# A change to a kernel

A Trainium2 kernel in Tile. Each change is traced through the code before it is run; then its result is given, and at the end why.

## The inputs

From the reference program:

~~~python
D_MODEL = 1024
BATCH = 1
SEQ = 1024
DEPTH = 1
N_MEM = 256
A_HEADS = 4
A_HEAD_DIM = 64
A_V_DIM = 2 * A_HEAD_DIM
B_GROUPS = ((128, 1), (512, 4), (2048, 16))
B_HEADS_PER_GROUP = 4
B_HEAD_DIM = 128
C_HEADS = 4
C_HEAD_DIM = 128
N_BRANCHES = 3
BRANCH_WIDTH = 512
D_FF = -(-8 * D_MODEL // (3 * 256)) * 256
Q_BLOCK = 128
EPS = 1e-6
ALIBI_MAX_BIAS = 8.0
A_QK_COLS = A_HEADS * 2 * A_HEAD_DIM
A_V_COLS = A_HEADS * A_V_DIM
B_COLS = len(B_GROUPS) * B_HEADS_PER_GROUP * B_HEAD_DIM
C_Q_COLS = C_HEADS * C_HEAD_DIM
IN_SIZES = (A_QK_COLS, A_QK_COLS, A_V_COLS, B_COLS, B_COLS, B_COLS, C_Q_COLS)
D_IN = sum(IN_SIZES)
DEPTH_2 = 2
MEM_LEN = 256
HEAD_DIM = 64
N_MIX_HEADS = D_MODEL // HEAD_DIM
N_MEM_HEADS = 4
N_TOK_HEADS = N_MIX_HEADS - N_MEM_HEADS
TOK_WIDTH = N_TOK_HEADS * HEAD_DIM
MEM_WIDTH = N_MEM_HEADS * HEAD_DIM
MIX_WIDTH = TOK_WIDTH + MEM_WIDTH
Q_LORA = 384
KV_LORA = 256
QK_NOPE = 64
QK_ROPE = 32
V_DIM = HEAD_DIM
QK_DIM = QK_NOPE + QK_ROPE
CONV_W = 4
def setup_inputs(seed=0):
    out = dict(first_inputs(seed))
    for name, value in second_inputs(seed + 1).items():
        if name != "x":
            out[name + "_2"] = value
    return out
def setup_inputs(seed=0):
    import zlib
    import numpy as np
    out = dict(_drawn_inputs(seed))
    spreads = {}
    factors = {'norm_mix': 3.367,
     'b_gate': 8.0,
     'a_q_norm': 5.952,
     'a_k_norm': 6.366,
     'a_lambda_k1': 8.0,
     'a_lambda_q2': 8.0,
     'a_subln': 6.578,
     'b_q_norm': 8.0,
     'b_k_norm': 8.0,
     'mem_norm': 8.0,
     'c_q_norm': 8.0,
     'c_k_norm': 8.0,
     'norm_ffn': 3.95,
     'mem_2': 3.108,
     'mla_q_norm_2': 8.0,
     'mla_w_uq_2': 2.713,
     'mla_kv_norm_2': 8.0,
     'lru_conv_b_2': 6.271,
     'lru_b_rgate_2': 64.0,
     'lru_b_igate_2': 64.0,
     'w_mem_kv_2': 2.995,
     'ln_g_2': 3.972,
     'ln_b_2': 3.506}
    for name, (base, spread) in spreads.items():
        noise = np.random.default_rng([zlib.crc32(name.encode()), seed]).standard_normal(out[name].shape)
        drawn = base * np.exp(spread * noise) if base else spread * noise
        out[name] = __import__('jax').numpy.asarray(drawn.astype(out[name].dtype))
    for name, factor in factors.items():
        out[name] = (out[name] * factor).astype(out[name].dtype)
    return out
~~~

## The kernel

This version passes the check below. Parts that the changes do not touch are left out, as marked.

~~~python
import math
from contextlib import contextmanager
from itertools import chain, islice
import concourse.bass as bass
import concourse.tile as tile
from concourse import mybir
from concourse.masks import make_identity
F32 = mybir.dt.float32
F32R = mybir.dt.float32r
F16 = mybir.dt.float16
I32 = mybir.dt.int32
AF = mybir.ActivationFunctionType
ALU = mybir.AluOpType
AX = mybir.AxisListType
PSUM = bass.MemoryType.PSUM
DRAM = bass.MemoryType.DRAM
P = 128
T = 1024
D = 1024
NTB = T // P
DFF = 2816
EPS = 1e-6
ALPHA = 4.0 ** 0.25
LAMBDA_INIT = 0.8 - 0.6 * math.exp(-0.3 * 0)
SLOPES_A = [2.0 ** (-8.0 * i / 4) for i in range(1, 5)]
SLOPES_B = [2.0 ** (-8.0 * i / 12) for i in range(1, 13)]
DILATION = [1, 4, 16]
MASKED = -(2.0 ** 100)
INV_FREQ = [
    float.fromhex(s)
    for s in (
        "0x1.0000000000000p+0", "0x1.1feb340000000p-1", "0x1.43d1360000000p-2", "0x1.6c310e0000000p-3",
        "0x1.99999a0000000p-4", "0x1.ccab860000000p-5", "0x1.030dc40000000p-5", "0x1.235a720000000p-6",
        "0x1.47ae140000000p-7", "0x1.7089380000000p-8", "0x1.9e7c6e0000000p-9", "0x1.d22a500000000p-10",
        "0x1.0624de0000000p-10", "0x1.26d42c0000000p-11", "0x1.4b96be0000000p-12", "0x1.74eea60000000p-13",
    )
]
def two_pi_parts(n, bits):
    from fractions import Fraction
    two_pi = Fraction(6283185307179586476925286766559005768394, 10 ** 39)
    parts = []
    for i in range(n):
        e = math.floor(math.log2(float(two_pi)))
        q = Fraction(2) ** (e - bits + 1)
        v = (two_pi // q) * q if i < n - 1 else Fraction(float(two_pi))
        parts.append(float(v))
        two_pi -= v
    return parts
class Kernel:
    def __init__(self, tc, ins, out):
        self.tc, self.nc, self.I, self.out = tc, tc.nc, ins, out
        self.n = 0
    BASE = {"wr": 2, "wh": 4, "wl": 4, "st1": 10, "st2": 8, "st4": 8, "st8": 4, "st8i": 1, "st12": 2, "lw": 1}
    PHASES = [
        {"pa": 9, "pe": 6, "px": 2, "hl": 2, "nm": 2, "sq": 2, "oa": 1, "bb": 1, "bst": 3, "bcs": 2, "gt": 2, "ev": 3},
        {"pa": 9, "pe": 8, "px": 4, "nm": 2, "sq": 1, "ev": 4},
        {"ct": 10, "u": 4, "hl": 8, "nm": 2, "ev": 2, "rp": 1, "kr": 2},
        {"pb": 8, "e": 2, "u": 4, "hl": 3, "nm": 2, "ev": 2, "av": 1},
        {"pb": 7, "u": 8, "gb": 2, "hl": 2, "nm": 4, "ev": 3, "bns": 2, "av": 1},
    ]
    BANKS = [
        {"mm": 3, "sc": 2, "tr": 2, "pv": 1},
        {"mm": 6, "tr": 2},
        {"mm": 5, "tr": 2, "pv": 1},
        {"mm": 1, "sc": 2, "tr": 2, "pv": 1},
        {"mm": 3, "sc": 1, "tr": 2, "pv": 1},
    ]
    @contextmanager
    def phase(self, i):
        with self.tc.tile_pool(name=f"p{i}", bufs=1) as self.work, self.tc.tile_pool(
            name=f"ps{i}", bufs=1, space=PSUM
        ) as self.psp:
            self.bufs, self.banks = self.PHASES[i], self.BANKS[i]
            yield
    def name(self, s):
        self.n += 1
        return f"{s}{self.n}"
    def sb(self, tag, shape, dtype=F32):
        pool, bufs = (self.base, self.BASE) if tag in self.BASE else (self.work, self.bufs)
        return pool.tile(list(shape), dtype, name=self.name(tag), tag=tag, bufs=bufs[tag])
    def pa(self, shape=(P, 1024), dtype=F32):
        return self.sb("pa", shape, dtype)
    def pb(self, shape=(P, 1024), dtype=F32):
        return self.sb("pb", shape, dtype)
    def pe(self, shape=(P, 1024), dtype=F32):
        return self.sb("pe", shape, dtype)
    def px(self, shape=(P, 1024), dtype=F32):
        return self.sb("px", shape, dtype)
    def hl(self):
        t = self.sb("hl", (P, 2, 512), F32R)
        return t, t[:, 0, :], t[:, 1, :]
    def ev(self, shape=(P, 512), dtype=F32):
        return self.sb("ev", shape, dtype)
    def t2(self, name):
        return self.tp.tile([P, 4, 512], F32R, name=self.name(name), tag="t2", bufs=8)
    def st(self, n):
        return self.sb(f"st{n}", (P, n))
    def ps(self, tag):
        return self.psp.tile([P, 512], F32, name=self.name(tag), tag=tag, bufs=self.banks[tag])
    def ps2(self, tag):
        return self.psp.tile([P, 1024], F32, name=self.name(tag), tag=tag, bufs=self.banks[tag])
    def scratch(self, shape, s="scr"):
        nm = self.name(s)
        return self.dram.tile(list(shape), F32, name=nm, tag=nm)
    def dma(self, out, in_):
        self.nc.sync.dma_start(out=out, in_=in_)
    def split(self, h, l, src, scale=None):
        nc = self.nc
        if scale is None:
            nc.scalar.copy(h, src)
            nc.vector.tensor_sub(l, src, h.bitcast(F32))
        else:
            nc.scalar.activation(out=h, in_=src, func=AF.Copy, scale=scale)
            nc.vector.scalar_tensor_tensor(
                out=l, in0=src, scalar=scale, in1=h.bitcast(F32), op0=ALU.mult, op1=ALU.subtract
            )
    def weights(self, parts, a, b, eng=None):
        n = a * b
        ts = [self.sb(tag, (P, 1024), dt) for tag, dt in (("wr", F32), ("wh", F32R), ("wl", F32R))]
        raw, hi, lo = [t[:, :n].rearrange("p (a b) -> p a b", a=a) for t in ts]
        for dst, src in parts:
            self.dma(dst(raw), src)
        self.nc.scalar.copy(ts[1][:, :n], ts[0][:, :n])
        (eng or self.weight_lo).tensor_tensor(
            out=ts[2][:, :n], in0=ts[0][:, :n], in1=ts[1][:, :n].bitcast(F32), op=ALU.subtract
        )
        return hi, lo
    def slab(self, w, c0, n=128):
        k = w.shape[0] // P
        h, l = self.weights([(lambda t: t, w.rearrange("(k p) m -> p k m", p=P)[:, :, c0:c0 + n])], k, n)
        return [(h[:, i, :], l[:, i, :]) for i in range(k)]
    def pieces(self, w, c0, n, eng=None):
        k = w.shape[0] // P
        out = []
        for i in range(0, k, 2):
            m = min(2, k - i)
            src = w[i * P:(i + m) * P, c0:c0 + n].rearrange("(k p) m -> p k m", p=P)
            h, l = self.weights([(lambda t: t, src)], m, n, eng)
            out += [(h[:, j, :], l[:, j, :]) for j in range(m)]
        return out
    def mm3(self, out, pairs):
        terms = [t for (ah, al), (bh, bl) in pairs for t in ((ah, bh), (ah, bl), (al, bh))]
        self.mmf(out, terms)
    def mmw(self, out, pairs, side, first):
        if not first:
            return self.mm3(out, pairs)
        head, tail = [], []
        for (ah, al), (bh, bl) in pairs:
            head += [(ah, bh), (al, bh) if side else (ah, bl)]
            tail.append((ah, bl) if side else (al, bh))
        self.mmf(out, head + tail)
    def mmf(self, out, pairs, stop=True):
        n = len(pairs)
        for i, (a, b) in enumerate(pairs):
            self.nc.tensor.matmul(out, lhsT=a, rhs=b, start=(i == 0), stop=(stop and i == n - 1))
    def rstd(self, ss, n, d):
        nc = self.nc
        r = self.st(n)
        nc.gpsimd.tensor_scalar(r, ss, 1.0 / d, EPS, op0=ALU.mult, op1=ALU.add)
        nc.gpsimd.tensor_tensor(out=r, in0=r, in1=self.neghalf.to_broadcast([P, n]), op=ALU.pow)
        return r
    def row_rstd(self, x, d):
        ss = self.st(2)
        for i in range(2):
            junk = self.sb("sq", (P, 512))
            self.nc.scalar.activation(
                out=junk[:, :d // 2], in_=x[:, i * d // 2:(i + 1) * d // 2], func=AF.Square, accum_out=ss[:, i:i + 1]
            )
        s1 = self.st(1)
        self.nc.gpsimd.tensor_tensor(out=s1, in0=ss[:, 0:1], in1=ss[:, 1:2], op=ALU.add)
        return self.rstd(s1, 1, d)
    def transpose4(self, srcs, rows=P):
        ps = self.ps("tr")
        for j, s in enumerate(srcs):
            self.nc.tensor.transpose(ps[:rows, j * P:(j + 1) * P], s, self.ident)
        return ps
    def to_fm(self, src, dst, tb):
        for half in range(2):
            ps = self.transpose4([src[:, (half * 4 + j) * P:(half * 4 + j + 1) * P] for j in range(4)])
            v = ps.rearrange("p (c t) -> p c t", c=4)
            h, l = dst(half, tb)
            self.split(h, l, v)
    def constants(self):
        nc, c, I = self.nc, self.cst, self.I
        self.ident = c.tile([P, P], F32, name="ident")
        make_identity(nc, self.ident)
        self.neghalf = c.tile([P, 1], F32, name="neghalf")
        nc.gpsimd.memset(self.neghalf, -0.5)
        self.base_e = c.tile([P, 1], F32, name="base_e")
        nc.gpsimd.memset(self.base_e, math.e)
        self.ident_r = c.tile([P, P], F32R, name="ident_r")
# ... lines 192 to 197 left out
        self.mask_r = c.tile([P, P], F32R, name="mask_r")
        nc.vector.tensor_copy(self.mask_r, m)
    def small_constants(self):
        nc, c, I = self.nc, self.cst, self.I
# ... lines 202 to 211 left out
        self.neglam = c.tile([P, 1], F32, name="neglam")
        nc.vector.tensor_sub(self.neglam, ex[:, 1:2], ex[:, 0:1])
        nc.vector.tensor_scalar(self.neglam, self.neglam, LAMBDA_INIT, None, op0=ALU.subtract)
        g = c.tile([P, 6], F32, name="gains")
# ... lines 216 to 220 left out
        self.gk = c.tile([P, 3], F32, name="gk")
# ... lines 222 to 226 left out
        self.g_sub = c.tile([P, 1], F32, name="g_sub")
        self.dma(self.g_sub, I["a_subln"].rearrange("o d -> d o"))
        nc.vector.tensor_scalar(self.g_sub, self.g_sub, 1.0 - LAMBDA_INIT, None, op0=ALU.mult)
        self.hb_gate = c.tile([P, 24], F32, name="hb_gate")
        self.dma(self.hb_gate, I["b_gate"].rearrange("o (c p) -> p (o c)", p=P))
        nc.vector.tensor_scalar(self.hb_gate, self.hb_gate, 0.5, None, op0=ALU.mult)
        self.gains_mla = c.tile([P, 5], F32, name="gains_mla")
        self.dma(self.gains_mla[:, 0:3], I["mla_q_norm_2"].rearrange("o (c p) -> p (o c)", p=P))
        self.dma(self.gains_mla[:, 3:5], I["mla_kv_norm_2"].rearrange("o (c p) -> p (o c)", p=P))
    def rope_tables(self):
        nc, c = self.nc, self.cst
        self.cos = c.tile([P, NTB, 16], F32, name="cos")
        self.sin2 = c.tile([P, NTB, 2, 16], F32, name="sin2")
# ... lines 240 to 266 left out
        out = self.sb("nm", (P, 512))
# ... lines 268 to 287 left out
        nc, I = self.nc, self.I
# ... lines 289 to 296 left out
                ps = self.ps("mm")
# ... lines 298 to 309 left out
    def mem_kv_2(self):
        I = self.I
# ... lines 312 to 315 left out
        for layer in range(2):
# ... lines 317 to 319 left out
                ps = self.ps("mm")
# ... lines 321 to 329 left out
                ps = self.ps("mm")
# ... lines 331 to 335 left out
    def make_hT(self):
        nc, I = self.nc, self.I
        self.hT = [self.tp.tile([P, 4, T], F32R, name=self.name("hT"), tag="t4", bufs=4) for _ in range(4)]
        gain = self.pa()
        for tb in range(NTB):
# ... lines 341 to 352 left out
    def hT_lhs(self, k, tb, g):
        out = []
        for t in (self.hT[k // 4], self.hT[2 + k // 4]):
            t = t[:, k % 4, :]
            if g == 0:
                out.append(t[:, tb * P:(tb + 1) * P])
            elif g == 1:
                r, j = tb // 2, tb % 2
                out.append(t.rearrange("p (i r) -> p r i", r=4)[:, r, j * P:(j + 1) * P])
            else:
                out.append(t.rearrange("p (i r) -> p r i", r=8)[:, tb, :])
        return tuple(out)
    def hT_rhs(self, k, th):
        return tuple(t[:, k % 4, th * 512:(th + 1) * 512] for t in (self.hT[k // 4], self.hT[2 + k // 4]))
    def in_proj(self, c0, g, evac, w=None):
        w = w or self.pieces(self.I["w_in"][0], c0, 512)
        for tb in range(NTB):
            ps = self.ps("mm")
            self.mmw(ps, [(self.hT_lhs(k, tb, g), w[k]) for k in range(8)], 1, tb == 0)
            evac(tb, ps)
    def gates(self):
        nc, I = self.nc, self.I
        self.gate_s = [[self.scratch([P, 512], "gate") for _ in range(2)] for _ in range(24)]
        for c in range(24):
            w = self.slab(I["w_gate"][0], c * P)
            for th in range(2):
                ps = self.ps("mm")
                self.mmw(ps, [(w[k], self.hT_rhs(k, th)) for k in range(8)], 0, th == 0)
                t = self.sb("gt", (P, 512))
                nc.scalar.activation(out=t, in_=ps, func=AF.Tanh, scale=0.5, bias=self.hb_gate[:, c:c + 1])
                self.dma(self.gate_s[c][th], t)
            yield
    def evac_qk(self, dst, nh, hd, scale):
        def f(tb, ps):
            n = self.head_norm(ps, nh, hd)
            tp = self.transpose4([n[:, j * P:(j + 1) * P] for j in range(4)])
            t, h, l = self.hl()
            self.split(h, l, tp, scale=scale)
            for i in range(2):
                self.dma(
                    dst[:, i, :, tb * P:(tb + 1) * P].rearrange("h p t -> p h t"),
                    t[:, i, :].bitcast(F32).rearrange("p (h t) -> p h t", h=4),
                )
        return f
    def evac_v(self, dst):
        def f(tb, ps):
            t = self.ev()
            self.nc.vector.tensor_copy(t, ps)
            self.dma(dst[tb * P:(tb + 1) * P, :], t)
        return f
    def proj_a(self, w0):
        self.aq = self.scratch([4, 2, P, T], "aq")
        self.ak = self.scratch([4, 2, P, T], "ak")
        self.av = self.scratch([T, 512], "av")
        self.in_proj(0, 0, self.evac_qk(self.aq, 8, 64, None), w0)
        self.in_proj(512, 0, self.evac_qk(self.ak, 8, 64, self.gk[:, 0:1]))
        self.in_proj(1024, 0, self.evac_v(self.av))
# ... lines 410 to 486 left out
                on = self.sb("nm", (P, 4, P))
# ... lines 488 to 491 left out
    def store_out(self, branch, chunk, th, src, scale):
        t, h, l = self.hl()
        self.split(h, l, src, scale=scale)
        self.dma(self.outT[branch][th][:, :, chunk, :], t.bitcast(F32))
    def proj_c(self):
        self.cq = self.scratch([4, 2, P, T], "cq")
        self.in_proj(6144, 0, self.evac_qk(self.cq, 4, 128, None))
    def softmax_rows(self, tiles, e, scale):
        nc = self.nc
        nm, l, r = self.st(4), self.st(4), self.st(4)
        n = 4 // len(tiles)
        for i, ps in enumerate(tiles):
# ... lines 504 to 551 left out
            def f(tb, ps):
                n = self.head_norm(ps, 4, 128)
                tp = self.transpose4([n[:, j * P:(j + 1) * P] for j in range(4)])
                t = self.ev()
                if scale is None:
                    self.nc.scalar.copy(t, tp)
                else:
                    self.nc.scalar.activation(out=t, in_=tp, func=AF.Copy, scale=scale)
                self.dma(
                    dst[:, :, tb * P:(tb + 1) * P].rearrange("h p t -> p h t"), t.rearrange("p (h t) -> p h t", h=4)
                )
# ... lines 563 to 574 left out
        pattern, base = [([[0, 1], [1, 256]], -64), ([[-128, 2], [1, 256]], 0), ([[0, 1], [1, 128]], 0)][g]
# ... lines 576 to 588 left out
    def token_rows(self, ap, g, th):
        if g == 0:
            return ap[th * 512:(th + 1) * 512, :].rearrange("(t p) c -> p t c", p=P)
        if g == 1:
            return ap.rearrange("(j p r) c -> p r j c", p=P, r=4)[:, 2 * th:2 * th + 2]
        return ap.rearrange("(p r) c -> p r c", r=8)[:, 4 * th:4 * th + 4]
# ... lines 595 to 666 left out
                o = self.sb("ev", (P, 4, P))
# ... lines 668 to 675 left out
        for th in range(2):
# ... lines 677 to 685 left out
        for tb in range(NTB):
# ... lines 687 to 727 left out
        nc, I = self.nc, self.I
        gain = self.pa()
        self.dma(gain, I["norm_ffn"][0:1, :].to_broadcast([P, D]))
        self.h2T, self.x1 = [], []
        for th in range(2):
# ... lines 733 to 750 left out
                    ps = self.ps("mm")
# ... lines 752 to 756 left out
                        acc = self.sb("nm", (P, 512))
# ... lines 758 to 771 left out
                    ps = self.ps("mm")
# ... lines 773 to 783 left out
    def fm_rhs(self, x, k, th):
        t = x[th]
        return t[k // 4][:, k % 4, :], t[2 + k // 4][:, k % 4, :]
    def fm_lhs(self, x, k, tb):
        c = slice(tb % 4 * P, (tb % 4 + 1) * P)
        t = x[tb // 4]
        return t[k // 4][:, k % 4, c], t[2 + k // 4][:, k % 4, c]
    def ffn(self):
        nc, I = self.nc, self.I
        groups = [(0, 4), (4, 4), (8, 4), (12, 4), (16, 3), (19, 3)]
        self.xres = [self.scratch([P, D], "xres") for _ in range(NTB)]
        for gi, (c0, n) in enumerate(groups):
            acts = []
            for c in range(c0, c0 + n):
# ... lines 798 to 800 left out
                for th in range(2):
                    pg, pu = self.ps("mm"), self.ps("mm")
                    self.mmw(pg, [(wg[k], self.fm_rhs(self.h2T, k, th)) for k in range(8)], 0, th == 0)
                    s = self.ev()
                    nc.scalar.activation(out=s, in_=pg, func=AF.Silu)
                    self.mmw(pu, [(wu[k], self.fm_rhs(self.h2T, k, th)) for k in range(8)], 0, th == 0)
                    nc.vector.tensor_tensor(out=s, in0=s, in1=pu, op=ALU.mult)
                    cols = slice(th * 512, (th + 1) * 512)
                    self.split(ah[:, cols], al[:, cols], s)
                acts.append((ah, al))
            last = gi == len(groups) - 1
            if last:
                self.xT = [[self.t2("xT") for _ in range(4)] for _ in range(2)]
            for ch in range(2):
                w = self.pieces(I["w_ffn_down"][0, c0 * P:(c0 + n) * P], ch * 512, 512)
                for tb in range(NTB):
                    ps = self.ps("mm")
                    c = slice(tb * P, (tb + 1) * P)
                    self.mmw(ps, [((acts[k][0][:, c], acts[k][1][:, c]), w[k]) for k in range(n)], 1, tb == 0)
                    xc = self.x1[tb][:, ch * 512:(ch + 1) * 512]
                    nc.vector.tensor_tensor(out=xc, in0=xc, in1=ps, op=ALU.add)
                    if last and ch == 1:
                        self.finish_x(self.x1[tb], tb)
    def finish_x(self, x, tb):
        self.dma(self.xres[tb], x)
        hT, c = self.xT[tb // 4], slice(tb % 4 * P, (tb % 4 + 1) * P)
        self.to_fm(x, lambda half, _: (hT[half][:, :, c], hT[2 + half][:, :, c]), tb)
    def fm_proj(self, w, c0, evac, ths=(0, 1)):
        s = self.slab(w, c0)
        for th in ths:
            ps = self.ps("mm")
            self.mmw(ps, [(s[k], self.fm_rhs(self.xT, k, th)) for k in range(8)], 0, th == ths[0])
            evac(th, ps)
    def gate_2(self, w, c0, ths=(0, 1)):
        nc = self.nc
        for c in range(8):
            def f(th, ps, c=c):
                t = self.ev()
                nc.scalar.activation(out=t, in_=ps, func=AF.Tanh, scale=0.5)
                nc.vector.scalar_tensor_tensor(out=t, in0=t, scalar=1.0, in1=ps, op0=ALU.add, op1=ALU.mult)
                self.dma(self.sg[c][th], t)
            self.fm_proj(w, c0 + c * P, f, ths)
            yield
    def q_mem_2(self, w, c0, ths=(0, 1)):
        for c in range(2):
            def f(th, ps, c=c):
                t, h, l = self.hl()
                self.split(h, l, ps)
                self.dma(
                    self.qm[:, c * P:(c + 1) * P, th * 512:(th + 1) * 512].rearrange("i p t -> p i t"), t.bitcast(F32)
                )
            self.fm_proj(w, c0 + c * P, f, ths)
            yield
    def stacked_pv(self, es, v, kcs, dst):
        nc = self.nc
        pv = self.ps("pv")
        for i, (kc, t0) in enumerate(kcs):
            tp = self.ps("tr")
            for t in range(t0, 4):
                nc.tensor.transpose(tp[:, t * P:(t + 1) * P], es[t][:, kc * P:(kc + 1) * P], self.ident)
            _, ph, pl = self.hl()
            c = slice(t0 * P, 512)
            self.split(ph[:, c], pl[:, c], tp[:, c])
            nc.tensor.matmul(pv[:, c], lhsT=v[:, kc, :], rhs=ph[:, c], start=(i == 0), stop=False)
            nc.tensor.matmul(pv[:, c], lhsT=v[:, kc, :], rhs=pl[:, c], start=False, stop=(i == len(kcs) - 1))
        o = self.sb("av", (P, 512))
        nc.scalar.copy(o[0:64], pv[64:128])
        nc.vector.tensor_tensor(out=o[0:64], in0=o[0:64], in1=pv[0:64], op=ALU.add)
        self.dma(dst, o[0:64])
    def mem_attn_2(self, layer, th):
        nc = self.nc
        for hd in range(4):
            page, v = self.pb(dtype=F32R), self.sb("nm", (P, 2, P), F32R)
            q, k1, k2 = page[:, 0:512], page[:, 512:768], page[:, 768:1024]
            rows = slice(hd * 64, hd * 64 + 64)
            for i in range(2):
                half, other = slice(i * 64, i * 64 + 64), slice(64 - i * 64, 128 - i * 64)
                self.dma(q[half].bitcast(F32), self.qm[i, rows, th * 512:(th + 1) * 512])
                self.dma(k1[half].bitcast(F32), self.mk[layer][i, rows, :])
                self.dma(k2[other].bitcast(F32), self.mk[layer][i, rows, :])
            self.dma(
                v.bitcast(F32), self.mv[layer][:, hd].rearrange("(k p) i e -> p k (i e)", p=P)
            )
            ps = self.ps2("sc")
            for t in range(4):
                c = slice(t * P, (t + 1) * P)
                self.mmf(ps[:, t * 256:(t + 1) * 256], [(q[:, c], k1), (q[:, c], k2)])
            e = self.sb("u", (P, 4, 256))
            self.softmax_rows([ps], e, 64 ** -0.5)
            self.stacked_pv(
                [e[:, t, :] for t in range(4)], v, [(0, 0), (1, 0)],
                self.tok[6 + hd // 2][th][hd % 2 * 64:hd % 2 * 64 + 64, :],
            )
            yield
    def mix_out(self, layer, ths, tok, sg, xres, final):
        nc, I = self.nc, self.I
        if ths[0] == 0:
            self.gb = [self.sb("gb", (P, D)) for _ in range(2)]
            self.dma(self.gb[0], I["ln_g_2"][layer:layer + 1, :].to_broadcast([P, D]))
            self.dma(self.gb[1], I["ln_b_2"][layer:layer + 1, :].to_broadcast([P, D]))
        y, u = {}, {}
        order = (6, 7, 0, 1, 2, 3, 4, 5)
        for ch in range(2):
            w = None
            for th in ths:
                if ch == 0:
                    y[th] = [self.t2("y") for _ in range(4)]
                    for c in order:
                        a, b = self.ev(), self.sb("nm", (P, 512))
                        self.dma(a, tok[c][th])
                        self.dma(b, sg[c][th])
                        nc.vector.tensor_tensor(out=a, in0=a, in1=b, op=ALU.mult)
                        self.split(y[th][c // 4][:, c % 4, :], y[th][2 + c // 4][:, c % 4, :], a, scale=0.5)
                        yield
                    u[th] = [self.sb("u", (P, D)) for _ in range(4)]
                    for t in range(4):
                        self.dma(u[th][t], xres[th * 4 + t])
                w = w or self.pieces(I["w_out_2"][layer], ch * 512, 512, nc.vector)
                if ch == 1 and not final:
                    self.xT[th] = [self.t2("xT") for _ in range(4)]
                for t in range(4):
                    tb = th * 4 + t
                    ps = self.ps("mm")
                    c = slice(t * P, (t + 1) * P)
                    self.mmw(ps, [
                        ((y[th][k // 4][:, k % 4, c], y[th][2 + k // 4][:, k % 4, c]), w[k]) for k in order
                    ], 1, t == 0 and th == ths[0])
                    uc = u[th][t][:, ch * 512:(ch + 1) * 512]
                    nc.vector.scalar_tensor_tensor(out=uc, in0=uc, scalar=ALPHA, in1=ps, op0=ALU.mult, op1=ALU.add)
                    if ch == 1:
                        self.layer_norm(u[th][t])
                        if final:
                            self.dma(self.out[0, tb * P:(tb + 1) * P, :], u[th][t])
                        else:
                            self.finish_x(u[th][t], tb)
                    yield
    def layer_norm(self, u):
        nc = self.nc
        bs = self.sb("bns", (P, 2, nc.vector.BN_STATS_DIM))
        for i in range(2):
            nc.vector.bn_stats(out=bs[:, i, :], in_=u[:, i * 512:(i + 1) * 512])
        mv = self.st(2)
        nc.vector.bn_aggr(out=mv, in_=bs)
        r = self.rstd(mv[:, 1:2], 1, 1.0)
        nc.vector.tensor_scalar(u, u, mv[:, 0:1], r, op0=ALU.subtract, op1=ALU.mult)
        nc.vector.tensor_tensor(out=u, in0=u, in1=self.gb[0], op=ALU.mult)
        nc.gpsimd.tensor_tensor(out=u, in0=u, in1=self.gb[1], op=ALU.add)
    def rope(self, out, x, tb, nh):
        nc = self.nc
        halves = lambda t: t.rearrange("p h (a b) -> p h a b", a=2)
        cos = self.cos[:, tb].unsqueeze(1).unsqueeze(1).to_broadcast([P, nh, 2, 16])
        tmp = self.sb("rp", (P, nh, 32))
        for i in range(2):
            nc.vector.tensor_tensor(
                out=tmp[:, :, i * 16:i * 16 + 16], in0=x[:, :, 16 - i * 16:32 - i * 16],
                in1=self.sin2[:, tb, i].unsqueeze(1).to_broadcast([P, nh, 16]), op=ALU.mult,
            )
        nc.vector.tensor_tensor(out=halves(out), in0=halves(x), in1=cos, op=ALU.mult)
        nc.vector.tensor_tensor(out=out, in0=out, in1=tmp, op=ALU.add)
    def mla_in(self):
        nc, I = self.nc, self.I
        w_in = I["mla_w_in_2"][0]
        self.kr = self.scratch([2, 32, T], "kr")
        cT = [tuple(self.sb("ct", (P, T), F32R) for _ in range(2)) for _ in range(5)]
        for part, (c0, n, nch, g0) in enumerate(((0, 384, 3, 0), (384, 288, 2, 3))):
# ... lines 966 to 973 left out
                    ps = self.ps("mm")
                    self.mmw(ps[:, :n], [(self.fm_lhs(self.xT, k, tb), w[k]) for k in range(8)], 1, tb == 0)
                    sq = self.sb("nm", (P, 512))
# ... lines 977 to 1000 left out
        nc, I = self.nc, self.I
# ... lines 1002 to 1012 left out
                ps = self.ps("mm")
# ... lines 1014 to 1024 left out
                ps = self.ps("mm")
# ... lines 1026 to 1039 left out
                    ps = self.ps("mm")
# ... lines 1041 to 1057 left out
    def mla_attn(self, th):
        nc = self.nc
        nk = 512 * (th + 1)
        for hd in range(12):
            q = self.pb((P, 2, 512), F32R)[0:96]
            if th == 0:
                kk = self.pb((P, 2, 512), F32R)
                k = [kk[0:96, i, :] for i in range(2)]
            else:
                k = [self.pb(dtype=F32R)[0:96] for _ in range(2)]
            v = self.pb((P, nk // P, P), F32R)
            self.dma(
                q.bitcast(F32), self.qT[:, hd * 96:(hd + 1) * 96, th * 512:(th + 1) * 512].rearrange("i p t -> p i t")
            )
            for i in range(2):
                self.dma(k[i][0:64].bitcast(F32), self.kT[i, hd * 64:hd * 64 + 64, :nk])
                self.dma(k[i][64:96].bitcast(F32), self.kr[i, :, :nk])
            self.dma(v.bitcast(F32), self.vS[:nk, hd].rearrange("(k p) i e -> p k (i e)", p=P))
            es = []
            if th == 1:
                unit = self.sb("e", (P, 3328))
            for t in range(4):
                tb = th * 4 + t
                n = (tb + 1) * P
                qc = slice(t * P, (t + 1) * P)
                if th == 1:
                    e0 = t * 512 + t * (t + 1) // 2 * P
                    e = unit[:, e0:e0 + n]
                else:
                    if t % 2 == 0:
                        ep = self.sb("u", (P, 2, 512))
                    e = ep[:, t % 2, :]
                if th == 1 or t % 2 == 0:
                    ps = self.ps2("sc")
                off = 0 if th == 1 else t % 2 * 512
                for lo in range(0, n, 512):
                    hi = min(n, lo + 512)
                    self.mmf(ps[:, off + lo:off + hi], [
                        (q[:, 0, qc], k[0][:, lo:hi]), (q[:, 0, qc], k[1][:, lo:hi]), (q[:, 1, qc], k[0][:, lo:hi]),
                    ], hi < n)
                nc.tensor.matmul(
                    ps[:, off + n - P:off + n], lhsT=self.ident_r, rhs=self.mask_r, start=False, stop=True
                )
                m, l = self.st(1), self.st(1)
                nc.vector.tensor_reduce(out=m, in_=ps[:, off:off + n], axis=AX.X, op=ALU.max, negate=True)
                nc.scalar.activation(out=e[:, :n], in_=ps[:, off:off + n], func=AF.Exp, bias=m, accum_out=l)
                r = self.st(1)
                nc.vector.reciprocal(r, l)
                if t % 2 == 0:
                    nc.gpsimd.tensor_tensor(out=e[:, :n], in0=e[:, :n], in1=r.to_broadcast([P, n]), op=ALU.mult)
                else:
                    nc.vector.tensor_scalar(e[:, :n], e[:, :n], r, None, op0=ALU.mult)
                es.append(e)
            self.stacked_pv(
                es, v, [(kc, max(0, kc - 4 * th)) for kc in range(4 * th + 4)],
                self.tok[hd // 2][th][hd % 2 * 64:hd % 2 * 64 + 64, :],
            )
            yield
    def lru_constants(self):
        nc, I, c = self.nc, self.I, self.cst
        v6 = lambda ap: ap.rearrange("o (c p) -> p (o c)", p=P)
        self.cw = c.tile([P, 4, 6], F32, name="conv_w")
        for t in range(4):
            self.dma(self.cw[:, t, :], v6(I["lru_conv_w_2"][0, t:t + 1, :]))
        lc = c.tile([P, 6, 6], F32, name="lru_c")
# ... lines 1123 to 1146 left out
        self.u_tail = c.tile([P, 6, 3], F32, name="u_tail")
        nc.vector.memset(self.u_tail, 0.0)
        self.h_tail = c.tile([P, 6], F32, name="h_tail")
        nc.vector.memset(self.h_tail, 0.0)
        self.gw = self.scratch([P, 6, 4, P], "gw")
        for g, k in enumerate(("lru_w_rgate_2", "lru_w_igate_2")):
            raw, h, l = (self.sb("u", (P, 6, P), dt) for dt in (F32, F32R, F32R))
            nc.gpsimd.memset(raw, 0.0)
            for j in range(2):
                b = slice(j * 64, j * 64 + 64)
                self.dma(raw[b, :, b], I[k][0].rearrange("(c j) a b -> j a c b", j=2)[j])
            self.split(h, l, raw)
            self.dma(self.gw[:, :, 2 * g, :], h.bitcast(F32))
            self.dma(self.gw[:, :, 2 * g + 1, :], l.bitcast(F32))
    def lru(self, th):
        nc = self.nc
        w_in = self.I["lru_w_in_2"][0]
        state = []
        for c in range(6):
            col = slice(c, c + 1)
            page, page2 = self.pb(), self.pb()
            xc, dd, tau, ti, u = page[:, :512], page[:, 512:], page2[:, :512], page2[:, 512:], page2[:, 0:515]
            gw = self.sb("nm", (P, 4, P), F32R)
            self.dma(gw.bitcast(F32), self.gw[:, c])
            nc.gpsimd.tensor_copy(u[:, 0:3], self.u_tail[:, c, :])
            def f(th, ps):
                nc.scalar.copy(u[:, 3:515], ps)
                nc.scalar.activation(out=xc, in_=ps, func=AF.Identity, scale=self.cw[:, 3, col], bias=self.conv_b[:, col])
            self.fm_proj(w_in, c * P, f, (th,))
            nc.gpsimd.tensor_copy(self.u_tail[:, c, :], u[:, 512:515])
            for tap in range(3):
                nc.vector.scalar_tensor_tensor(
                    out=xc, in0=u[:, tap:tap + 512], scalar=self.cw[:, tap, col], in1=xc, op0=ALU.mult, op1=ALU.add
                )
            _, xh, xl = self.hl()
            self.split(xh, xl, xc)
            ps2 = self.ps2("sc")
            for g in range(2):
                ps = ps2[:, g * 512:g * 512 + 512]
                self.mm3(ps, [((gw[:, 2 * g, :], gw[:, 2 * g + 1, :]), (xh, xl))])
                if g == 0:
                    t = self.ev()
                    nc.scalar.activation(out=t, in_=ps, func=AF.Tanh, scale=0.5, bias=self.hbr[:, col])
                    nc.scalar.activation(out=tau, in_=t, func=AF.Tanh, scale=self.sp2[:, col], bias=self.sp2[:, col])
                    nc.scalar.activation(out=dd, in_=t, func=AF.Exp, scale=self.nsp4[:, col], bias=self.nsp4[:, col])
                else:
                    nc.scalar.activation(out=ti, in_=ps, func=AF.Tanh, scale=0.5, bias=self.hbi[:, col])
            nc.vector.tensor_scalar(dd, dd, 0.5, 0.5, op0=ALU.mult, op1=ALU.add)
            t = self.ev()
            nc.vector.scalar_tensor_tensor(out=t, in0=tau, scalar=1.0, in1=dd, op0=ALU.add, op1=ALU.mult)
            nc.vector.scalar_tensor_tensor(out=t, in0=t, scalar=2.0, in1=dd, op0=ALU.subtract, op1=ALU.mult)
            nc.vector.scalar_tensor_tensor(out=xc, in0=ti, scalar=1.0, in1=xc, op0=ALU.add, op1=ALU.mult)
            nc.gpsimd.tensor_tensor(out=xc, in0=xc, in1=t, op=ALU.mult)
            nc.vector.tensor_scalar(dd, t, -2.0, -1.0, op0=ALU.mult, op1=ALU.add)
            state.append((c, xc, dd, tau, ti))
            if c % 3 == 2:
                for _, _, _, tau, _ in state:
                    nc.scalar.activation(out=tau, in_=tau, func=AF.Sqrt)
                for c2, xc, dd, tau, hs in state:
                    nc.gpsimd.tensor_tensor(out=xc, in0=xc, in1=tau, op=ALU.mult)
                    nc.vector.tensor_tensor_scan(
                        out=hs, data0=dd, data1=xc, initial=self.h_tail[:, c2:c2 + 1], op0=ALU.mult, op1=ALU.subtract
                    )
                    nc.gpsimd.tensor_copy(self.h_tail[:, c2:c2 + 1], hs[:, 511:512])
                    self.dma(self.tok[c2][th], hs)
                state = []
            yield
    def run(self):
        tc, nc = self.tc, self.nc
        pool = lambda name, **k: tc.tile_pool(name=name, bufs=1, **k)
        with pool("dram", space=DRAM) as self.dram, pool("cst") as self.cst, pool("base") as self.base:
            self.outT = [[self.scratch([P, 2, 4, 512], "outT") for _ in range(2)] for _ in range(3)]
            self.bqkv, self.b_out = {}, {}
            with pool("t4") as self.tp, self.phase(0):
                self.weight_lo = nc.gpsimd
                self.constants()
                w0 = self.make_hT()
                self.small_constants()
                self.proj_a(w0)
                self.proj_c()
                self.mem_kv()
                self.mem_kv_2()
                projs = chain(*(self.proj_b(g) for g in range(3)))
                self.interleave((self.attn_a(), 8), (projs, 9))
                rest = chain(self.attn_c(), *(self.attn_b(g) for g in range(3)), self.combine_b())
                self.interleave((rest, 40), (self.gates(), 24))
            with pool("t2") as self.tp:
                with self.phase(1):
                    self.weight_lo = nc.vector
                    self.merge_and_out()
                    self.ffn()
                self.weight_lo = nc.gpsimd
                self.block_2()
    def interleave(self, *streams):
        live = [[g, n, 0] for g, n in streams]
        while live:
            s = min(live, key=lambda s: s[2] / s[1])
            s[2] += 1
            if next(s[0], self) is self:
                live.remove(s)
    def block_2(self):
        I = self.I
        w0, w1 = I["mla_w_in_2"][0], I["lru_w_in_2"][0]
        halves = lambda n: [[self.scratch([P, 512], n) for _ in range(2)] for _ in range(8)]
        tok0, sg0 = self.tok, self.sg = halves("tok"), halves("sg")
        x0 = self.xres
        run = lambda *g: [None for _ in chain(*g)]
        with self.phase(2):
            self.rope_tables()
            self.lru_constants()
            cT = self.mla_in()
            self.mla_qkv(cT)
        with self.phase(3):
            self.qm = self.scratch([2, 256, T], "qm")
            run(self.q_mem_2(w0, 1696))
            run(self.mla_attn(0), self.mem_attn_2(0, 0), self.mem_attn_2(0, 1), self.mla_attn(1))
            run(self.gate_2(w0, 672))
        with self.phase(4):
            x1 = self.xres = [self.scratch([P, D], "xres") for _ in range(NTB)]
            for th in range(2):
                run(self.mix_out(0, (th,), tok0, sg0, x0, False))
            self.qm = self.scratch([2, 256, T], "qm")
            tok1, sg1 = self.tok, self.sg = halves("tok"), halves("sg")
            gate = self.gate_2(w1, 768)
            run(self.q_mem_2(w1, 1792, (0,)))
            self.interleave((self.lru(0), 6), (islice(gate, 4), 4), (self.mem_attn_2(1, 0), 4))
            run(self.q_mem_2(w1, 1792, (1,)))
            self.interleave((self.lru(1), 6), (gate, 4), (self.mem_attn_2(1, 1), 4))
            run(self.mix_out(1, (0, 1), tok1, sg1, x1, True))
_INS = [
    "x", "mem", "norm_mix", "w_in", "w_gate", "b_gate", "a_q_norm", "a_k_norm", "a_lambda_q1", "a_lambda_k1",
    "a_lambda_q2", "a_lambda_k2", "a_subln", "b_q_norm", "b_k_norm", "mem_norm", "w_mem_kv", "c_q_norm",
    "c_k_norm", "w_branch", "w_out", "norm_ffn", "w_ffn_gate", "w_ffn_up", "w_ffn_down", "mem_2", "positions_2",
    "mla_w_in_2", "mla_q_norm_2", "mla_w_uq_2", "mla_kv_norm_2", "mla_w_ukv_2", "lru_w_in_2", "lru_conv_w_2",
    "lru_conv_b_2", "lru_w_rgate_2", "lru_b_rgate_2", "lru_w_igate_2", "lru_b_igate_2", "lru_lambda_2",
    "w_mem_kv_2", "w_out_2", "ln_g_2", "ln_b_2",
]
def kernel(**inputs):
    import numpy as np
    import concourse.bacc as bacc
    from concourse.bass_utils import run_bass_kernel_spmd
    nc = bacc.Bacc("TRN2", target_bir_lowering=False, num_devices=1)
    arrays, aps = {}, {}
    for name in _INS:
        a = np.ascontiguousarray(inputs[name])
        arrays["in_" + name] = a
        aps[name] = nc.dram_tensor("in_" + name, a.shape, mybir.dt.from_np(a.dtype), kind="ExternalInput").ap()
    out = nc.dram_tensor("out_0", (1, T, D), F32, kind="ExternalOutput").ap()
    with tile.TileContext(nc, schedule_with_timeline_sim=True) as tc:
        Kernel(tc, aps, out).run()
    r = run_bass_kernel_spmd(nc, [arrays], core_ids=[0])
    return r.results[0]["out_0"]
~~~

## The check

Each version is built for the chip and then run in the instruction-level simulator with its race detector on. The run must end, and the outputs must be finite and agree with the reference within bounds. A version can fail by a data race, a semaphore race, a deadlock, NaN or inf, wrong values, a read of memory that it has not written, or a refusal by the build. The simulator fills memory that was never written with NaN and refuses most reads of bytes that still belong to an earlier tile. Tile gives a tile its slot at its first write; tiles of one tag take their slots in the order in which the code first writes them, while other ready work may be reordered; a deadlock over slots is found when the kernel is built.

## Change 1, to the kernel above

~~~diff
--- before.py
+++ after.py
@@ -56,7 +56,7 @@
         {"pa": 9, "pe": 8, "px": 4, "nm": 2, "sq": 1, "ev": 4},
         {"ct": 10, "u": 4, "hl": 8, "nm": 2, "ev": 2, "rp": 1, "kr": 2},
         {"pb": 8, "e": 2, "u": 4, "hl": 3, "nm": 2, "ev": 2, "av": 1},
-        {"pb": 7, "u": 8, "gb": 2, "hl": 2, "nm": 4, "ev": 3, "bns": 2, "av": 1},
+        {"pb": 8, "u": 8, "gb": 2, "hl": 2, "nm": 4, "ev": 3, "bns": 2, "av": 1},
     ]
     BANKS = [
         {"mm": 3, "sc": 2, "tr": 2, "pv": 1},
@@ -129,14 +129,14 @@
         k = w.shape[0] // P
         h, l = self.weights([(lambda t: t, w.rearrange("(k p) m -> p k m", p=P)[:, :, c0:c0 + n])], k, n)
         return [(h[:, i, :], l[:, i, :]) for i in range(k)]
-    def pieces(self, w, c0, n, eng=None):
+    def pieces(self, w, c0, n, eng=None, order=None):
         k = w.shape[0] // P
-        out = []
-        for i in range(0, k, 2):
+        out = {}
+        for i in order or range(0, k, 2):
             m = min(2, k - i)
             src = w[i * P:(i + m) * P, c0:c0 + n].rearrange("(k p) m -> p k m", p=P)
             h, l = self.weights([(lambda t: t, src)], m, n, eng)
-            out += [(h[:, j, :], l[:, j, :]) for j in range(m)]
+            out.update({i + j: (h[:, j, :], l[:, j, :]) for j in range(m)})
         return out
     def mm3(self, out, pairs):
         terms = [t for (ah, al), (bh, bl) in pairs for t in ((ah, bh), (ah, bl), (al, bh))]
@@ -831,6 +831,7 @@
             ps = self.ps("mm")
             self.mmw(ps, [(s[k], self.fm_rhs(self.xT, k, th)) for k in range(8)], 0, th == ths[0])
             evac(th, ps)
+            yield
     def gate_2(self, w, c0, ths=(0, 1)):
         nc = self.nc
         for c in range(8):
@@ -839,8 +840,7 @@
                 nc.scalar.activation(out=t, in_=ps, func=AF.Tanh, scale=0.5)
                 nc.vector.scalar_tensor_tensor(out=t, in0=t, scalar=1.0, in1=ps, op0=ALU.add, op1=ALU.mult)
                 self.dma(self.sg[c][th], t)
-            self.fm_proj(w, c0 + c * P, f, ths)
-            yield
+            yield from self.fm_proj(w, c0 + c * P, f, ths)
     def q_mem_2(self, w, c0, ths=(0, 1)):
         for c in range(2):
             def f(th, ps, c=c):
@@ -849,8 +849,7 @@
                 self.dma(
                     self.qm[:, c * P:(c + 1) * P, th * 512:(th + 1) * 512].rearrange("i p t -> p i t"), t.bitcast(F32)
                 )
-            self.fm_proj(w, c0 + c * P, f, ths)
-            yield
+            yield from self.fm_proj(w, c0 + c * P, f, ths)
     def stacked_pv(self, es, v, kcs, dst):
         nc = self.nc
         pv = self.ps("pv")
@@ -892,48 +891,51 @@
                 self.tok[6 + hd // 2][th][hd % 2 * 64:hd % 2 * 64 + 64, :],
             )
             yield
-    def mix_out(self, layer, ths, tok, sg, xres, final):
-        nc, I = self.nc, self.I
-        if ths[0] == 0:
-            self.gb = [self.sb("gb", (P, D)) for _ in range(2)]
-            self.dma(self.gb[0], I["ln_g_2"][layer:layer + 1, :].to_broadcast([P, D]))
-            self.dma(self.gb[1], I["ln_b_2"][layer:layer + 1, :].to_broadcast([P, D]))
-        y, u = {}, {}
-        order = (6, 7, 0, 1, 2, 3, 4, 5)
-        for ch in range(2):
-            w = None
-            for th in ths:
-                if ch == 0:
-                    y[th] = [self.t2("y") for _ in range(4)]
-                    for c in order:
-                        a, b = self.ev(), self.sb("nm", (P, 512))
-                        self.dma(a, tok[c][th])
-                        self.dma(b, sg[c][th])
-                        nc.vector.tensor_tensor(out=a, in0=a, in1=b, op=ALU.mult)
-                        self.split(y[th][c // 4][:, c % 4, :], y[th][2 + c // 4][:, c % 4, :], a, scale=0.5)
-                        yield
-                    u[th] = [self.sb("u", (P, D)) for _ in range(4)]
-                    for t in range(4):
-                        self.dma(u[th][t], xres[th * 4 + t])
-                w = w or self.pieces(I["w_out_2"][layer], ch * 512, 512, nc.vector)
-                if ch == 1 and not final:
-                    self.xT[th] = [self.t2("xT") for _ in range(4)]
-                for t in range(4):
-                    tb = th * 4 + t
-                    ps = self.ps("mm")
-                    c = slice(t * P, (t + 1) * P)
-                    self.mmw(ps, [
-                        ((y[th][k // 4][:, k % 4, c], y[th][2 + k // 4][:, k % 4, c]), w[k]) for k in order
-                    ], 1, t == 0 and th == ths[0])
-                    uc = u[th][t][:, ch * 512:(ch + 1) * 512]
-                    nc.vector.scalar_tensor_tensor(out=uc, in0=uc, scalar=ALPHA, in1=ps, op0=ALU.mult, op1=ALU.add)
-                    if ch == 1:
-                        self.layer_norm(u[th][t])
-                        if final:
-                            self.dma(self.out[0, tb * P:(tb + 1) * P, :], u[th][t])
-                        else:
-                            self.finish_x(u[th][t], tb)
-                    yield
+    Y_ORDER = (6, 7, 0, 1, 2, 3, 4, 5)
+    def mix_y(self, tok, sg, th, pages=None):
+        nc = self.nc
+        if pages:
+            t = [self.sb(pages, (P, 2, 512), F32R) for _ in range(8)]
+            y = [(t[c // 2][:, c % 2, :], t[4 + c // 2][:, c % 2, :]) for c in range(8)]
+        else:
+            t = [self.t2("y") for _ in range(4)]
+            y = [(t[c // 4][:, c % 4, :], t[2 + c // 4][:, c % 4, :]) for c in range(8)]
+        for c in self.Y_ORDER:
+            a, b = self.ev(), self.sb("nm", (P, 512))
+            self.dma(a, tok[c][th])
+            self.dma(b, sg[c][th])
+            nc.vector.tensor_tensor(out=a, in0=a, in1=b, op=ALU.mult)
+            self.split(*y[c], a, scale=0.5)
+        return y
+    def ln_gains(self, layer):
+        self.gb = [self.sb("gb", (P, D)) for _ in range(2)]
+        for t, k in zip(self.gb, ("ln_g_2", "ln_b_2")):
+            self.dma(t, self.I[k][layer:layer + 1, :].to_broadcast([P, D]))
+    def mix_u(self, xres, th):
+        u = [self.sb("u", (P, D)) for _ in range(4)]
+        for t in range(4):
+            self.dma(u[t], xres[th * 4 + t])
+        return u
+    def mix_w(self, layer, ch):
+        return self.pieces(self.I["w_out_2"][layer], ch * 512, 512, self.nc.vector, (6, 0, 2, 4))
+    def mix_out(self, w, y, u, th, ch, first, final):
+        nc = self.nc
+        if ch == 1 and not final:
+            self.xT[th] = [self.t2("xT") for _ in range(4)]
+        for t in range(4):
+            tb = th * 4 + t
+            ps = self.ps("mm")
+            c = slice(t * P, (t + 1) * P)
+            self.mmw(ps, [((y[k][0][:, c], y[k][1][:, c]), w[k]) for k in self.Y_ORDER], 1, first and t == 0)
+            uc = u[t][:, ch * 512:(ch + 1) * 512]
+            nc.vector.scalar_tensor_tensor(out=uc, in0=uc, scalar=ALPHA, in1=ps, op0=ALU.mult, op1=ALU.add)
+            if ch == 1:
+                self.layer_norm(u[t])
+                if final:
+                    self.dma(self.out[0, tb * P:(tb + 1) * P, :], u[t])
+                else:
+                    self.finish_x(u[t], tb)
+            yield
     def layer_norm(self, u):
         nc = self.nc
         bs = self.sb("bns", (P, 2, nc.vector.BN_STATS_DIM))
@@ -1172,7 +1174,7 @@
             def f(th, ps):
                 nc.scalar.copy(u[:, 3:515], ps)
                 nc.scalar.activation(out=xc, in_=ps, func=AF.Identity, scale=self.cw[:, 3, col], bias=self.conv_b[:, col])
-            self.fm_proj(w_in, c * P, f, (th,))
+            yield from self.fm_proj(w_in, c * P, f, (th,))
             nc.gpsimd.tensor_copy(self.u_tail[:, c, :], u[:, 512:515])
             for tap in range(3):
                 nc.vector.scalar_tensor_tensor(
@@ -1261,18 +1263,33 @@
             run(self.q_mem_2(w0, 1696))
             run(self.mla_attn(0), self.mem_attn_2(0, 0), self.mem_attn_2(0, 1), self.mla_attn(1))
             run(self.gate_2(w0, 672))
+            y0 = self.mix_y(tok0, sg0, 0)
         with self.phase(4):
             x1 = self.xres = [self.scratch([P, D], "xres") for _ in range(NTB)]
-            for th in range(2):
-                run(self.mix_out(0, (th,), tok0, sg0, x0, False))
+            self.ln_gains(0)
+            y1 = self.mix_y(tok0, sg0, 1, "pb")
+            for th, y in enumerate((y0, y1)):
+                u = self.mix_u(x0, th)
+                for ch in range(2):
+                    w = self.mix_w(0, ch)
+                    run(self.mix_out(w, y, u, th, ch, True, False))
             self.qm = self.scratch([2, 256, T], "qm")
             tok1, sg1 = self.tok, self.sg = halves("tok"), halves("sg")
             gate = self.gate_2(w1, 768)
             run(self.q_mem_2(w1, 1792, (0,)))
-            self.interleave((self.lru(0), 6), (islice(gate, 4), 4), (self.mem_attn_2(1, 0), 4))
+            self.interleave((self.lru(0), 12), (islice(gate, 10), 10), (self.mem_attn_2(1, 0), 4))
             run(self.q_mem_2(w1, 1792, (1,)))
-            self.interleave((self.lru(1), 6), (gate, 4), (self.mem_attn_2(1, 1), 4))
-            run(self.mix_out(1, (0, 1), tok1, sg1, x1, True))
+            lru = self.lru(1)
+            self.interleave((islice(lru, 6), 6), (gate, 6), (self.mem_attn_2(1, 1), 4))
+            self.ln_gains(1)
+            y0 = self.mix_y(tok1, sg1, 0)
+            u0, u1 = self.mix_u(x1, 0), self.mix_u(x1, 1)
+            w = self.mix_w(1, 0)
+            self.interleave((lru, 6), (self.mix_out(w, y0, u0, 0, 0, True, True), 4))
+            y1 = self.mix_y(tok1, sg1, 1)
+            run(self.mix_out(w, y1, u1, 1, 0, False, True))
+            w = self.mix_w(1, 1)
+            run(self.mix_out(w, y0, u0, 0, 1, True, True), self.mix_out(w, y1, u1, 1, 1, False, True))
 _INS = [
     "x", "mem", "norm_mix", "w_in", "w_gate", "b_gate", "a_q_norm", "a_k_norm", "a_lambda_q1", "a_lambda_k1",
     "a_lambda_q2", "a_lambda_k2", "a_subln", "b_q_norm", "b_k_norm", "mem_norm", "w_mem_kv", "c_q_norm",
~~~

### Trace

**Step 1. Hunks in diff order.**
- PHASES[4]: tag `pb` goes from 7 to 8 slots of 4096 bytes.
- `pieces`: takes an `order` and returns a dict keyed by chunk index; tags `wr` (2), `wh` (4), `wl` (4).
- `fm_proj`: becomes a generator that yields after each `evac`; tag `mm`.
- `gate_2`, `q_mem_2`: delegate with `yield from`, so one yield per (c, th).
- `mix_out`: split into `mix_y` (tags `t2` or `pb`, `ev`, `nm`), `ln_gains` (`gb`), `mix_u` (`u`), `mix_w` (`wr`/`wh`/`wl`) and a matmul part (`mm`).
- `lru`: gains a yield per channel after its projection.
- `block_2`: y0 of layer 0 is built in phase 3; y1 of layer 0 sits in `pb`; the layer 1 mix is interleaved with the second half of `lru(1)`.

**Step 2. Does `pb` 8 still fit?**
The phase 4 sum in bytes:
- `t2` 8×8192 = 65536.
- `wr` 8192, `wh` 16384, `wl` 16384, for a running total of 106496.
- `pb` 32768, `u` 32768, `gb` 8192, `hl` 8192, `nm` 8192, `ev` 6144, `av` 2048, for a running total of 204800.
- `bns` is about 96, or 48 per tile.
- The printed constants (three 512-byte squares, `cos` 512, `sin2` 1024, `cw`, `lc`, tails, gains) come to roughly 3.6 KB.
- The `st` tags add about 1.1 KB.

That is near 210000 bytes. The Trainium skill (SBUF) gives about 208 KiB usable, 212992 bytes. The visible total fits with a few KB left. `lw` is in left-out lines, so the sum is not complete.

**Step 3. Does the dict from `pieces` break an indexer?**
With order None and k=8, i runs 0, 2, 4, 6 and the keys are 0..7. `in_proj` uses `w[k]`, `ffn` uses `w[k]` and the printed `mla_in` line uses `w[k]`. With (6, 0, 2, 4), m = 2 each time and all eight keys appear. The lookup is by key, so the weights match `Y_ORDER`. Uses in left-out lines are not visible. Nothing printed disagrees.

**Step 4. Is every generator now driven?**
The printed callers of `fm_proj` are `gate_2`, `q_mem_2` and `lru`, all with `yield from`. `gate_2` over both halves yields 8×2 = 16 times. `islice(gate, 10)` takes c=0..4, and the later stream `(gate, 6)` takes c=5..7 and exhausts it, since `interleave` removes a stream only when `next` returns the sentinel. All sg1 tiles are therefore written before any `mix_y(tok1, ...)`.

**Step 5. Do slabs held across a yield exhaust `wh`?**
A gate slab is read at th=0, then again after one yield. With weights 12, 10 and 4, `lru` starts one slab per two yields, so one or two other slabs come between. Four slots cover that. The `gw` tile of tag `nm` also spans a yield; `mem_attn_2` may take a slot or two of four in between and reads them within its own step.

**Step 6. The `t2` slots at layer 0.**
xT[0] and xT[1] fill eight. y0 in phase 3 takes xT[0]'s four, after `run(self.gate_2(w0, 672))`, the last reader. In phase 4 the new xT[0] takes old xT[1]'s slots, already fully read. The new xT[1] takes y0's slots after the th=0 `mix_out`. No later reader of the old tiles exists, because `self.xT[th]` is rebound. y1's eight pages use all eight `pb` slots, with no other `pb` request before its last read. Clean.

**Step 7. The `t2` and `u` slots at layer 1.**
y0 of layer 1 takes xT[0]'s slots. Its readers (`q_mem_2` th 0, `lru(0)`, `gate`) are all emitted earlier. y0 needs tok1[c][0], written by `lru(0)` and `mem_attn_2(1, 0)`, and sg1[c][0], written by `gate`. u0 and u1 take eight `u` slots, and the last `mem_attn_2` has finished with them. These do not block.

**Step 8. The weights `w = self.mix_w(1, 0)`: how many slots, and how long held?**
w_out_2[1] has 1024 rows (MIX_WIDTH), so k = 8. `pieces` calls `weights` four times with 2×512 = 1024 columns. Each call takes one `wh` and one `wl` tile. Four tiles fill all of `"wh": 4` and all of `"wl": 4`.

Readers of that `w` are `mix_out(w, y0, u0, 0, 0, ...)` in the interleave, and `mix_out(w, y1, u1, 1, 0, False, True)` after it. A slot is released only after every reader of the tile, so all four stay occupied until the th=1 matmuls.

**Step 9. What asks for a `wh` slot in between?**
`islice(lru, 6)` with two yields per channel ends at the closing yield of c=2. Channels 3, 4 and 5 remain. They run in `self.interleave((lru, 6), (self.mix_out(w, y0, u0, 0, 0, True, True), 4))`.

At c=3, `lru` calls `fm_proj`, whose `s = self.slab(w, c0)` calls `weights`, which writes `ts[1]`, a fifth `wh` tile. It is first written after `mix_w`'s tiles in code order, so it cannot overtake them; it must wait for a `wh` slot from `w`.

**Step 10. Can that slot ever be freed?**
The last reader of `w` needs y1. `y1 = self.mix_y(tok1, sg1, 1)` does `self.dma(a, tok[c][th])` for c in 6, 7, 0..5 with th=1, including tok1[3][1], tok1[4][1] and tok1[5][1]. Those are written by `self.dma(self.tok[c2][th], hs)` in the c=3..5 half of `lru(1)`, after the scan, which needs the c=3 projection from the blocked slab.

The circle is: c=3 slab → release of a `w` tile → th=1 matmul → y1 → tok1[3][1] → c=3 slab. Every one of the four `w` tiles is read by the th=1 matmuls, as `Y_ORDER` sums over all eight k. No slot escapes the circle.

Could reordering help? No: the edges are data and slot dependencies, and the order of first writes within a tag is fixed. y1 also needs `t2` slots from xT[1], which the c=3..5 projections still read; that closes a second circle through the same slab.

**Step 11. Remaining places.**
`ln_gains(1)` takes `gb` slots after layer 0's norms finish. PSUM use is unchanged: mm 3, sc one double, tr 2, pv 1, which is eight banks. The final `mix_w(1, 1)` would follow normally, had the circle been absent.

**Step 12. Forecast.**
Space looks met on the printed figures and no unwritten read was found. The slot circle on `wh`/`wl` holds on every schedule and should be found when the kernel is built, ahead of any numeric result. The version is expected to fail by deadlock.

Verdict before the run: it deadlocks (chance of passing: 4 in 100).

### Result

The version deadlocked.

~~~text
DeadlockException: Deadlock detected!
Tile wh5134_25579 (needed by I-25582, InstTensorCopy from kernel.py::123) is waiting for a slot of tag 'wh' of pool 'base' (bufs=4); all of that tag's slots are held by wh5119_25550, wh5122_25556, wh5125_25562, wh5128_25568.
Tile wr5158_25784 (needed by I-25787, InstDMACopy from kernel.py::106) is waiting for a slot of tag 'wr' of pool 'base' (bufs=2); all of that tag's slots are held by wr5133_25578, wr5146_25694.
Tile nm5174_25896 (needed by I-25898, InstDMACopy from kernel.py::106) is waiting for a slot of tag 'nm' of pool 'p4' (bufs=4); all of that tag's slots are held by nm5132_25575, nm5145_25691, nm5157_25781, nm5172_25889.
If the tiles on a line above must be live at the same time, raise bufs= for their tag or give some of them another tag.
  line 1312, in kernel: with tile.TileContext(nc, schedule_with_timeline_sim=True) as tc:
~~~

## Trying a fix

Steps 8 to 10 found this. wh5134 is the fifth `wh` tile, the c=3 slab's; wh5119, wh5122, wh5125 and wh5128 are `mix_w(1, 0)`'s four. The `wr` and `nm` lines follow from it. The repair must emit every `lru(1)` slab before `mix_w(1, 0)`.

~~~diff
--- before.py
+++ after.py
@@ -1285,6 +1285,7 @@
             y0 = self.mix_y(tok1, sg1, 0)
             u0, u1 = self.mix_u(x1, 0), self.mix_u(x1, 1)
+            run(islice(lru, 5))
             w = self.mix_w(1, 0)
-            self.interleave((lru, 6), (self.mix_out(w, y0, u0, 0, 0, True, True), 4))
+            self.interleave((lru, 1), (self.mix_out(w, y0, u0, 0, 0, True, True), 4))
             y1 = self.mix_y(tok1, sg1, 1)
             run(self.mix_out(w, y1, u1, 1, 0, False, True))
~~~

Five steps reach the yield after the c=5 projection, so no slab is requested while `w` holds the four slots. Its slots wait only on earlier slabs, and y1's `t2` slots only on projections already emitted. The c=5 `gw` tile spans the yield, but `mix_w` takes no `nm`, and `lru` goes first on the tie. The remaining risk is the space total near 210000 bytes, which rests partly on left-out lines; the patch adds no tile. Chance of passing: 89 in 100.

The patched version passed the check.

The run confirms that the slot circle is gone and the space suffices; the patched version was not run on a chip. The patch cures the fault. It gives up issuing layer 1's first mix among the c=3..5 steps of `lru(1)`: since `lru` goes first on the tie, its closing c=5 step also comes before the first step of `mix_out`. The weights of `mix_w(1, 0)` are still issued ahead of that step. "The repair must emit every `lru(1)` slab" overstates: hi and lo tiles of `mix_w(1, 0)` under another tag would also break this `wh`/`wl` circle, though by step 2's sum phase 4 has no room for eight more tiles of 4096 bytes.

## Why change 1 failed

The message shows all slots of a tag held at once, and a tile keeps its slot until its last reader. A set of tiles must therefore not fill its tag when the last reader of every one of them waits on work that asks for a slot of that tag later in the code. The first kernel was protected because its `mix_out` for layer 1, with its weights, began after all of `lru(1)`.

On a chip. The build stops while the instructions are being ordered, so no program exists and nothing reaches a chip.

The trace in hindsight. The forecast was right, and by the true cause. Steps 8 to 10 decided it. Step 5 overcounts: between the two reads of a gate slab `lru` starts no slab or one, never two, so four slots still cover it. Likewise `mem_attn_2` takes at most one `nm` slot while a `gw` tile spans its yield. Recounted: 204800 bytes in step 2, 16 gate yields in step 4, six `lru` yields to the end of c=2 in step 9, eight banks in step 11.

Step 10's second circle through `t2` follows from the code, but the message does not list that tag. It goes through the same slab, so the patched version does not have it: the c=3..5 projections are issued before `mix_w(1, 0)` and need no slot from `w`.

Step 2 rested on the left-out `lw` and an unprinted `BN_STATS_DIM`. The patched version keeps `pb` at 8, so the space suffices.

To carry over. When a change writes a set of tiles, such as weights, earlier than the work that feeds their last readers, count the tiles against the tag's `bufs`, and check whether that work needs a slot of the same tag and whether any tile of the set is released without it.
